# PEER second product: two of the sixteen output chunks accumulated in PSUM across groups, with `v_added` recounted

A Trainium2 kernel in raw Bass, reviewed for correctness before it was run.

## The reference

~~~python
import jax, jax.numpy as jnp
from jax import lax
import numpy as np
D_MODEL = 2048
BATCH = 1
SEQ = 512
DEPTH = 1
D_PLE = 256
RMS_EPS = 1e-6
POOL_WINDOWS = (2, 4, 8, 16)
N_POOL_GROUPS = 4
POOL_GROUP_DIM = 128
D_POOL = N_POOL_GROUPS * POOL_GROUP_DIM
N_HEADS = 12
QK_NOPE_DIM = 128
QK_ROPE_DIM = 64
QK_HEAD_DIM = QK_NOPE_DIM + QK_ROPE_DIM
V_HEAD_DIM = 128
Q_LORA_RANK = 512
KV_LORA_RANK = 512
D_ATTN = N_HEADS * V_HEAD_DIM
ROPE_THETA = 10000.0
Q_BLOCK = 128
D_MIX = D_POOL + D_ATTN
D_IN = D_POOL + Q_LORA_RANK + KV_LORA_RANK + QK_ROPE_DIM
PEER_HEADS = 8
PEER_N_KEYS = 128
PEER_N_EXPERTS = PEER_N_KEYS * PEER_N_KEYS
PEER_TOPK = 16
PEER_HALF_DIM = 128
PEER_QUERY_DIM = 2 * PEER_HALF_DIM
PEER_TOKEN_CHUNK = 128
PEER_V_SCALE = 0.5
kernel_name = "hymba_pool_mla_peer_block"
def rmsnorm(x, g):
    xf = x.astype(jnp.float32)
    y = xf * lax.rsqrt(jnp.mean(xf * xf, axis=-1, keepdims=True) + RMS_EPS)
    return (y * g.astype(jnp.float32)).astype(x.dtype)
def rope_tables(positions):
    inv_freq = ROPE_THETA ** (-jnp.arange(0, QK_ROPE_DIM, 2, dtype=jnp.float32) / QK_ROPE_DIM)
    ang = positions.astype(jnp.float32)[..., None] * inv_freq
    return jnp.cos(ang), jnp.sin(ang)
def apply_rope(x, cos, sin):
    half = x.shape[-1] // 2
    x1, x2 = x[..., :half], x[..., half:]
    c = cos.astype(x.dtype)
    s = sin.astype(x.dtype)
    return jnp.concatenate([x1 * c - x2 * s, x2 * c + x1 * s], axis=-1)
def pool_mixer(xp, pool_w, pool_scale):
    b, s, _ = xp.shape
    xg = xp.astype(jnp.float32).reshape(b, s, N_POOL_GROUPS, POOL_GROUP_DIM)
    csum = jnp.cumsum(xg, axis=1)
    t = jnp.arange(s)
    outs = []
    for gi, w in enumerate(POOL_WINDOWS):
        c = csum[:, :, gi]
        lag = jnp.pad(c[:, :s - w], ((0, 0), (w, 0), (0, 0)))
        cnt = jnp.minimum(t + 1, w).astype(jnp.float32)[None, :, None]
        outs.append((c - lag) / cnt - xg[:, :, gi])
    pooled = jnp.stack(outs, axis=2).astype(xp.dtype)
    mixed = jnp.einsum('bsgc,gcd->bsgd', pooled, pool_w).reshape(b, s, D_POOL)
    return mixed * pool_scale
def mla_attention(q_c, kv_c, k_r, q_norm_g, w_uq, kv_norm_g, w_ukv, cos, sin):
    b, s, _ = q_c.shape
    q = (rmsnorm(q_c, q_norm_g) @ w_uq).reshape(b, s, N_HEADS, QK_HEAD_DIM)
    q_nope = q[..., :QK_NOPE_DIM]
    q_rope = apply_rope(q[..., QK_NOPE_DIM:], cos[:, :, None], sin[:, :, None])
    kv = (rmsnorm(kv_c, kv_norm_g) @ w_ukv).reshape(b, s, N_HEADS, QK_NOPE_DIM + V_HEAD_DIM)
    k_nope = kv[..., :QK_NOPE_DIM]
    v = kv[..., QK_NOPE_DIM:]
    k_rope = apply_rope(k_r, cos, sin)
    scale = QK_HEAD_DIM ** -0.5
    outs = []
    for qb in range(s // Q_BLOCK):
        q0 = qb * Q_BLOCK
        kend = q0 + Q_BLOCK
        sc = (jnp.einsum('bqhd,bkhd->bhqk', q_nope[:, q0:kend], k_nope[:, :kend])
              + jnp.einsum('bqhr,bkr->bhqk', q_rope[:, q0:kend], k_rope[:, :kend]))
        sc = sc.astype(jnp.float32) * scale
        causal = jnp.arange(kend)[None, :] <= (q0 + jnp.arange(Q_BLOCK))[:, None]
        sc = jnp.where(causal, sc, jnp.float32(-1e30))
        pr = jax.nn.softmax(sc, axis=-1).astype(v.dtype)
        outs.append(jnp.einsum('bhqk,bkhd->bqhd', pr, v[:, :kend]))
    o = jnp.concatenate(outs, axis=1)
    return o.reshape(b, s, D_ATTN)
def peer_ffn(xn, wq, sub_keys, u, v):
    b, s, d = xn.shape
    t = b * s
    xt = xn.reshape(t, d)
    q = (xt @ wq).reshape(t, PEER_HEADS, 2, PEER_HALF_DIM)
    sc = jnp.einsum('thpc,hpnc->thpn', q, sub_keys).astype(jnp.float32)
    top_v, top_i = lax.top_k(sc, PEER_TOPK)
    kk = PEER_TOPK * PEER_TOPK
    cand_v = (top_v[:, :, 0, :, None] + top_v[:, :, 1, None, :]).reshape(t, PEER_HEADS, kk)
    cand_id = (top_i[:, :, 0, :, None] * PEER_N_KEYS + top_i[:, :, 1, None, :]).reshape(t, PEER_HEADS, kk)
    best_v, best_pos = lax.top_k(cand_v, PEER_TOPK)
    expert = jnp.take_along_axis(cand_id, best_pos, axis=-1)
    gate = jax.nn.softmax(best_v, axis=-1).astype(xn.dtype)
    n_chunks = t // PEER_TOKEN_CHUNK
    def chunk_fn(args):
        xc, ec, gc = args
        hc = jnp.einsum('cd,chkd->chk', xc, u[ec])
        ac = gc * jax.nn.gelu(hc)
        return jnp.einsum('chk,chkd->cd', ac, v[ec])
    out = lax.map(chunk_fn, (
        xt.reshape(n_chunks, PEER_TOKEN_CHUNK, d),
        expert.reshape(n_chunks, PEER_TOKEN_CHUNK, PEER_HEADS, PEER_TOPK),
        gate.reshape(n_chunks, PEER_TOKEN_CHUNK, PEER_HEADS, PEER_TOPK)))
    return out.reshape(b, s, d)
def setup_inputs(seed: int = 0) -> dict:
    key = jax.random.key(seed)
    ks = jax.random.split(key, 24)
    f32 = jnp.float32
    nrm = lambda k, shape, sc: jax.random.normal(k, shape, f32) * sc
    gain = lambda k, shape: 1.0 + 0.02 * jax.random.normal(k, shape, f32)
    L = DEPTH
    return {
        "x": jax.random.normal(ks[0], (BATCH, SEQ, D_MODEL), f32),
        "p": jax.random.normal(ks[1], (DEPTH, BATCH, SEQ, D_PLE), f32),
        "positions": jnp.broadcast_to(jnp.arange(SEQ, dtype=jnp.int32), (BATCH, SEQ)),
        "mix_norm_g": gain(ks[2], (L, D_MODEL)),
        "w_in": nrm(ks[3], (L, D_MODEL, D_IN), D_MODEL ** -0.5),
        "pool_w": nrm(ks[4], (L, N_POOL_GROUPS, POOL_GROUP_DIM, POOL_GROUP_DIM), POOL_GROUP_DIM ** -0.5),
        "pool_scale": gain(ks[5], (L, D_POOL)),
        "q_norm_g": gain(ks[6], (L, Q_LORA_RANK)),
        "w_uq": nrm(ks[7], (L, Q_LORA_RANK, N_HEADS * QK_HEAD_DIM), Q_LORA_RANK ** -0.5),
        "kv_norm_g": gain(ks[8], (L, KV_LORA_RANK)),
        "w_ukv": nrm(ks[9], (L, KV_LORA_RANK, N_HEADS * (QK_NOPE_DIM + V_HEAD_DIM)), KV_LORA_RANK ** -0.5),
        "w_o": nrm(ks[10], (L, D_MIX, D_MODEL), D_MIX ** -0.5),
        "ffn_norm_g": gain(ks[11], (L, D_MODEL)),
        "peer_wq": nrm(ks[12], (L, D_MODEL, PEER_HEADS * PEER_QUERY_DIM), D_MODEL ** -0.5),
        "peer_sub_keys": nrm(ks[13], (L, PEER_HEADS, 2, PEER_N_KEYS, PEER_HALF_DIM), PEER_HALF_DIM ** -0.5),
        "peer_u": nrm(ks[14], (L, PEER_N_EXPERTS, D_MODEL), D_MODEL ** -0.5),
        "peer_v": nrm(ks[15], (L, PEER_N_EXPERTS, D_MODEL), PEER_V_SCALE),
        "ple_norm_g": gain(ks[16], (L, D_MODEL)),
        "ple_w_gate": nrm(ks[17], (L, D_MODEL, D_MODEL), D_MODEL ** -0.5),
        "ple_w_proj": nrm(ks[18], (L, D_PLE, D_MODEL), D_PLE ** -0.5),
        "final_norm_g": gain(ks[19], (D_MODEL,)),
    }
def reference(x, p, positions, mix_norm_g, w_in, pool_w, pool_scale, q_norm_g, w_uq,
              kv_norm_g, w_ukv, w_o, ffn_norm_g, peer_wq, peer_sub_keys, peer_u, peer_v,
              ple_norm_g, ple_w_gate, ple_w_proj, final_norm_g):
    cos, sin = rope_tables(positions)
    h = x
    o1 = D_POOL
    o2 = o1 + Q_LORA_RANK
    o3 = o2 + KV_LORA_RANK
    for i in range(DEPTH):
        z = rmsnorm(h, mix_norm_g[i]) @ w_in[i]
        y_pool = pool_mixer(z[..., :o1], pool_w[i], pool_scale[i])
        y_attn = mla_attention(z[..., o1:o2], z[..., o2:o3], z[..., o3:],
                               q_norm_g[i], w_uq[i], kv_norm_g[i], w_ukv[i], cos, sin)
        h = h + jnp.concatenate([y_pool, y_attn], axis=-1) @ w_o[i]
        h = h + peer_ffn(rmsnorm(h, ffn_norm_g[i]), peer_wq[i], peer_sub_keys[i], peer_u[i], peer_v[i])
        gate = jax.nn.sigmoid(rmsnorm(h, ple_norm_g[i]) @ ple_w_gate[i])
        h = h + gate * (p[i] @ ple_w_proj[i])
    return rmsnorm(h, final_norm_g)
_drawn_inputs = setup_inputs
def setup_inputs(seed=0):
    import zlib
    import numpy as np
    out = dict(_drawn_inputs(seed))
    spreads = {}
    factors = {'pool_scale': 18.488,
     'q_norm_g': 5.738,
     'kv_norm_g': 4.477,
     'ple_norm_g': 64.0,
     'final_norm_g': 8.472,
     'ffn_norm_g': 5.907}
    for name, (base, spread) in spreads.items():
        noise = np.random.default_rng([zlib.crc32(name.encode()), seed]).standard_normal(out[name].shape)
        drawn = base * np.exp(spread * noise) if base else spread * noise
        out[name] = __import__('jax').numpy.asarray(drawn.astype(out[name].dtype))
    for name, factor in factors.items():
        out[name] = (out[name] * factor).astype(out[name].dtype)
    return out
~~~

## The kernel before

This version passed the check below.

Parts that the change does not touch are left out, as marked.

~~~python
from contextlib import ExitStack
import concourse.bass as bass
import numpy as np
from concourse import mybir
F32 = mybir.dt.float32
F32R = mybir.dt.float32r
BF16 = mybir.dt.bfloat16
U32 = mybir.dt.uint32
I32 = mybir.dt.int32
ALU = mybir.AluOpType
ACT = mybir.ActivationFunctionType
AX = mybir.AxisListType
P = 128
T = 512
D = 2048
DC = D // P
TC = T // P
EPS = 1e-6
HEADS = 12
LC = 512 // P
QK = 192
SCALE = QK ** -0.5
WINDOWS = (2, 4, 8, 16)
PH = 8
TOPK = 16
NK = 128
HK = PH * TOPK
TD = 352
TCD = TD // P + 1
TK = 32
D_PLE = 256
U_IN = 0
N_IN = 13
U_HEAD0 = U_IN + N_IN
HEAD_HALF = 6
U_V = U_HEAD0 + 1
N_V = HEADS // 4
U_HEAD = U_V + N_V - 1
U_WO = U_HEAD + HEADS
U_WQ = U_WO + DC
GROUP = 4
N_GROUPS = NK // GROUP
U_ALONE = U_WQ + 2 * PH + 2 * (PH - 1)
ALONE = 12
U_BLOCK = U_ALONE + ALONE
PAIRS = 4
PLAIN = ALONE - PAIRS
GATE_UNITS = ALONE - PLAIN + 7
U_PEER = U_WQ + 2 * PH + N_GROUPS
PER_GROUP = 7
N_PEER = PER_GROUP * N_GROUPS
U_PROJ = U_PEER + N_PEER
U_AHEAD = U_PEER + 1 + PER_GROUP
N_AHEAD = U_PROJ - U_AHEAD
U_GATE = U_PROJ + 2
C_IDENT, C_IOTA, C_MASK, C_DUP = 0, 128, 256, 384
C_GAIN = 512
G_MIX, G_FFN, G_PLE, G_FIN, G_Q, G_KV, G_POOL = (C_GAIN + o for o in (0, 16, 32, 48, 64, 68, 72))
N_GAIN = 76
TB = 32
N_TB = TD // TB
PUT_TB = P // TB
ONE_TB = N_TB - PUT_TB
OH = 8
N_OH = ONE_TB * TB // OH
RUN = 4
ROWS = HK
EARLY = 8
ROWS_B = TK
ALL_ROWS = ROWS + ROWS_B
G_DOT = 15
def build_block(nc, x_t, p_t, positions, gains, consts, rope_cols, pool_inv, w_in, pool_w, w_head, w_v,
                w_o, w_q, keys, u_t, u_rows, v_t, v, w_proj, w_gate, out_t):
    ctx = ExitStack()
    with ctx:
        base = (nc.sbuf_base + 63) // 64 * 64
        h_dram = nc.dram_tensor("spilled_scores", (N_GROUPS, P, TD), F32, kind="Internal").ap()
        g_dram = nc.dram_tensor("gate_matrix", (N_TB, P, NK, TB), F32, kind="Internal").ap()
        def at(name, offset, shape, dtype=F32):
            return nc.alloc_sbuf_tensor_at(name, shape, dtype, offset=base + offset)
        K = 1024
        raw_whole = at("raw_whole", 0, [P, 16, P])
        raw = [raw_whole[:, 8 * s:8 * s + 8, :] for s in range(2)]
        w_hi = [at(f"w_hi{s}", (8 + 8 * s) * K, [P, 16, P], F32R) for s in range(2)]
        w_lo = [at(f"w_lo{s}", (24 + 8 * s) * K, [P, 16, P], F32R) for s in range(2)]
        h_at, one, two, rest = 40 * K, 72 * K, 136 * K, 200 * K
        h = at("h", h_at, [P, DC, T])
        x1_hi = at("x1_hi", one, [P, DC, T], F32R)
        v_all = at("v_all", one, [P, DC, T])
        x1_lo = at("x1_lo", one + 32 * K, [P, DC, T], F32R)
        x2_hi = at("x2_hi", two, [P, DC, T], F32R)
        x2_lo = at("x2_lo", two + 32 * K, [P, DC, T], F32R)
        w_hi.append(x2_hi[:, :, TD:TD + P])
        w_lo.append(x2_lo[:, :, TD:TD + P])
        ident = at("ident", rest, [P, P])
        iota = at("iota", rest + 512, [P, P])
# ... lines 97 to 179 left out
        H = TD * 4
# ... lines 181 to 205 left out
        bank = [ctx.enter_context(nc.psum_tensor(f"bank{i}", [P, T], F32)) for i in range(8)]
        def sem(name):
            return ctx.enter_context(nc.semaphore(name))
# ... lines 209 to 303 left out
        PER_TOPK = 23
        ROPE_STEPS = 11
        ACC = DC + 1
        def a_slot(m, par):
            return m if m or not par else GROUP
        def head_block(j):
            return j if j < HEAD_HALF else j - HEAD_HALF + 8
        def chunk(tensor, n):
            if isinstance(n, int):
                return tensor[:, n, :]
            return tensor[:, bass.ds(n, 1), :].rearrange("p a t -> p (a t)")
# ... lines 315 to 319 left out
            if g < G_DOT:
                return 10 if g in (4, 8, 12) else 11
            return 10 if g % 3 == 0 else 11
        def row_positions(g):
            skipped = {2: (0, 1, 2, 3, 4, 5, 7, 9, 10), 10: (7,), 11: ()}[group_rows(g)]
            return tuple(p for p in range(11) if p not in skipped)
        def b_places(g):
            if g < 2:
                return ((), (8, 9))[g]
            return (3, 6, 9) if g in (3, 5, 7, 9, 16, 17) else (5, 8)
        def a_places(g):
            return tuple(n for n in range(group_rows(g)) if n not in b_places(g))
        def first_place(g):
            return EARLY + sum(group_rows(j) for j in range(g))
        def first_a(g):
            since, k = (0, EARLY) if g < G_DOT else (G_DOT, 0)
            return k + sum(len(a_places(j)) for j in range(since, g))
        def first_b(g):
            return sum(len(b_places(j)) for j in range(0 if g < G_DOT else G_DOT, g))
        assert first_place(G_DOT) == ALL_ROWS and first_place(N_GROUPS - 2) == 2 * ALL_ROWS
        assert first_a(N_GROUPS - 2) == ROWS and first_b(N_GROUPS - 2) == ROWS_B
        def peer_unit(g, k):
            return g * PER_GROUP + U_PEER + 1 + k
        def peer_slot(k, par):
            return (U_PEER + 1 + k + par) % 2
        def ahead_buffer(k, par):
            return (7 * par + k + 1) % 2
        def ahead_loaded(g, k, par):
            return 56 * g + (8 * (k - ahead_buffer(k, par)) - 40)
        raw_two = (raw_b, raw)
        whole_two = (raw_b_whole, raw_whole)
        U_SPARE = U_ALONE + 2
        def place(u, slot):
            if slot == 0 and isinstance(u, int) and U_SPARE <= u <= U_PEER:
                return 2
            return slot
        def by_blocks(tile):
            return tile[:, :].rearrange("p (b t) -> p b t", t=TB)
        def by_quarters(tile):
            return tile[:, 0:TD].rearrange("p (c r) -> p c r", c=4)
        def spilled(n):
            return n * GROUP + GROUP - 1
        def quarters_before(q):
            return (q + 1) * 4 * GATE_UNITS // N_OH
# ... lines 364 to 369 left out
        def _(sp):
            def load_unit(u, halves, parts=(0, 1)):
                for s in parts:
                    if not isinstance(u, int) or u > 0:
                        sp.wait_ge(lo_ready, 2 * u - 1 + s)
                    dst, src = halves(s)
                    sp.dma_start(dst, src).then_inc(raw_loaded[s], 16)
            def load_peer(g, k, par, table, n, first=False):
                if first:
                    return load_unit(peer_unit(g, k), packed(table, n))
# ... lines 380 to 385 left out
            for i in range(4):
                if i < 2:
                    load_unit(0, packed(w_in, 0), parts=(i,))
                if i == 0:
                    sp.dma_start(h[:, 0:1, :], x_t[:, 0:1, :]).then_inc(x_first, 16)
                c = max(4 * i, 1)
                sp.dma_start(h[:, c:4 * i + 4, :], x_t[:, c:4 * i + 4, :]).then_inc(x_in[i], 16)
            sp.dma_start(ident[:, :], consts[:, C_IDENT:C_IDENT + P]).then_inc(const_in, 16)
# ... lines 394 to 450 left out
            sp.wait_ge(gates_put, 16 * TOPK * PH)
            sp.wait_ge(spill_stored, 16 * N_GROUPS)
            def load_g(g, par):
                sp.dma_start(g_tile[par][:, :, :, :],
                             g_dram[:, :, bass.ds(g * GROUP, GROUP), :].rearrange("b j i t -> j b i t")
                             ).then_inc(g_in[par], 16)
                sp.dma_start(h_pre[par][:, :, :], by_quarters(h_dram[g])).then_inc(h_in[par], 16)
            def peer_group(g, par, first=False, last=False):
                if not first:
                    for m in range(1, GROUP - 1):
                        load_peer(g, m - 1, par, u_t, g * GROUP + m)
                if not first and not last:
                    sp.wait_ge(e_gated, GROUP * g)
                    load_g(g + 1, 1 - par)
                    load_peer(g, 2, par, u_t, (g + 1) * GROUP)
# ... lines 466 to 488 left out
            for a, b in zip((0,) + ends, ends):
                sp.wait_ge(fin_ready, b)
                sp.dma_start(out_t[:, a:b, :], proj[:, a:b, :]).then_inc(out_stored, 16)
            sp.wait_ge(out_stored, 16 * len(ends))
        @block.tensor
        def _(pe):
            def passes(out, blk, slot, m_hi, m_lo, first, last):
                pe.matmul(out, w_hi[slot][:, blk, :], m_hi, start=first, stop=False)
                pe.matmul(out, w_hi[slot][:, blk, :], m_lo, start=False, stop=False)
                return pe.matmul(out, w_lo[slot][:, blk, :], m_hi, start=False, stop=last)
            def half_in(u, s):
                pe.wait_ge(lo_ready, 2 * u + 1 + s)
            def unit(u, slot, out, x_hi, x_lo, before=None, quarter_done=None):
                for b in range(16):
                    if b % 8 == 0:
# ... lines 504 to 529 left out
            for _ in range(26):
                pe.matmul(bank[6][:, 0:P], ones[:, :], ones[:, :], start=True, stop=True)
            unit_x1(0, 0, 0, before=lambda b: pe.wait_ge(x1_ready, b + 1))
            unit_x1(1, 1, 1)
            unit_x1(2, 0, 2)
# ... lines 535 to 661 left out
            pe.wait_ge(h_ready, DC - 1)
            unit_x2(U_WQ, U_WQ % 2, 0, before=lambda b: pe.wait_ge(x2_ready, b + 1))
            pe.wait_ge(acc_step, ACC)
            pe.matmul(bank[7][:, :], ones[:, :], acc[:, :], start=True, stop=True).then_inc(stat_sum, 1)
# ... lines 666 to 684 left out
            def sparse_rows(i):
                if i >= 2:
                    pe.wait_ge(rows_out, i - 1)
                for n in (2 * i, 2 * i + 1):
                    pe.wait_ge(stage_ready, n + 1)
# ... lines 690 to 693 left out
            def sparse_rows_b(i):
# ... lines 695 to 697 left out
                else:
                    pe.wait_ge(rows_out, 4 + i - 1)
                for j in range(4):
                    mm = pe.transpose(bank[6 + i % 2][:, j * P:(j + 1) * P], stage_b[i % 2][:, j, :], ident[:, :])
# ... lines 702 to 729 left out
            for e in range(6, PLAIN):
                alone(e)
            def g_group(q, s, first=False):
                pe.wait_ge(oh_g, q + 1)
                for half in range(2):
                    out = bank[6 + half]
                    if not first:
                        pe.wait_ge(g_out, 2 * q - 1 + half)
                    for t in range(4):
# ... lines 739 to 763 left out
                pe.wait_ge(acc_added, 3)
                for c in range(DC):
                    mm = pe.matmul(bank[6][:, c * TK:(c + 1) * TK], row_acc_b[:, c * P:(c + 1) * P], fold[:, :],
                                   start=True, stop=True)
                mm.then_inc(acc_turned, 1)
            for i in range(GATE_UNITS):
                gate_unit(i)
            def first_product(u, slot, b, scaled):
                if scaled is not None:
                    pe.wait_ge(e_scaled, scaled)
                unit_dense(u, slot, b)
            def late_product(g, par, u, slot):
                half_in(u, 0)
                half_in(u, 1)
                for i, m in enumerate((0, 3, 1, 2)):
                    if i == 0:
                        pe.wait_ge(e_ready, GROUP * g + GROUP - 1)
                    elif i == 3:
                        pe.wait_ge(e_ready, GROUP * g + GROUP)
                    for c in range(4):
                        if i == 0:
                            pe.wait_ge(v_added, 16 * g - 3 + c)
                        a = a_slot(m, par)
                        mm = passes(bank[2 + c][:, 0:TD], 4 * m + c, slot, a_hi[a][:, :], a_lo[a][:, :], i == 0, i == 3)
                        if i == 3:
                            mm.then_inc(v_done if c < 3 else weights_used, 1)
            def second_product(g, par, q, u, slot, first=False):
                if q == 0:
                    pe.wait_ge(e_ready, GROUP * g + GROUP)
                half_in(u, 0)
                half_in(u, 1)
                for c in range(4):
                    if not (first and q == 0):
                        pe.wait_ge(v_added, 16 * g + 4 * q - 3 + c)
                    for m in range(GROUP):
                        a = a_slot(m, par)
                        mm = passes(bank[2 + c][:, 0:TD], 4 * m + c, slot, a_hi[a][:, :], a_lo[a][:, :],
                                    m == 0, m == GROUP - 1)
                    mm.then_inc(v_done if c < 3 else weights_used, 1)
            def peer_group(g, par, first=False, last=False, turn=False):
                for k, scaled in enumerate((g * GROUP, g * GROUP + 1, g * GROUP + 3)[:2 if last else 3]):
                    first_product(peer_unit(g, k), peer_slot(k, par), (1 + k + par) % 2,
                                  scaled=None if first and k == 0 else scaled)
                    if first and k != 1:
                        sparse_rows_b(k)
                        sparse_rows_b(k + 1)
                    if turn and k < 2:
                        if k == 0:
                            pe.wait_ge(row_done, 2 * ALL_ROWS)
                        turn_acc(2 * k)
                        turn_acc(2 * k + 1)
                    if turn and k == 2:
                        fold_acc_b()
                for q in range(4):
                    k = 3 + q - (1 if last else 0)
                    u, slot = peer_unit(g, k), place(peer_unit(g, k), peer_slot(k, par))
                    if last and q == 0:
                        late_product(g, par, u, slot)
                    else:
                        second_product(g, par, q, u, slot, first)
            peer_group(0, 0, first=True)
            peer_group(1, 1)
            with pe.Fori(1, N_GROUPS // 2 - 1) as g2:
                peer_group(2 * g2, 0)
                peer_group(2 * g2 + 1, 1)
            peer_group(N_GROUPS - 2, 0, turn=True)
            peer_group(N_GROUPS - 1, 1, last=True)
            pe.wait_ge(p_ready, 2)
            for n in range(DC):
                u, b = U_PROJ + n // 8, n % 8 * 2
                if n % 4 == 0:
                    half_in(u, n // 4 % 2)
                if n >= 8:
                    pe.wait_ge(dve_proj_out if n % 2 else act_proj_out, n // 2 - 3)
                elif 2 <= n < 6:
                    pe.wait_ge(v_added, 16 * N_GROUPS - 5 + n)
                for c in range(2):
                    mm = passes(bank[n % 8][:, :], b + c, u % 2, pt_hi[:, c, :], pt_lo[:, c, :], c == 0, c == 1)
                mm.then_inc(weights_used if n % 8 == 7 else proj_done, 1)
            pe.wait_ge(x3_ready, DC)
            pe.wait_ge(act_proj_out, DC // 4 + 1)
            pe.wait_ge(dve_proj_out, DC // 4 + 1)
            unit_x2(U_GATE, U_GATE % 2, 0)
            pe.wait_ge(dve_proj_out, DC // 2)
            pe.wait_ge(acc_step, 2 * ACC)
            pe.matmul(bank[7][:, :], ones[:, :], acc[:, :], start=True, stop=True).then_inc(stat_sum, 1)
            unit_x2(U_GATE + 1, (U_GATE + 1) % 2, 1)
            with pe.Fori(1, DC // 2 - 1) as i:
                for k in range(2):
                    pe.wait_ge(gate_pre, 2 * i + k - 1)
                    unit_x2(2 * i + k + U_GATE, (U_GATE + k) % 2, k)
            def column_sums(out, squares):
                for q in range(TC):
                    mm = pe.matmul(out[:, 2 * q:2 * q + 2], squares[:, q * P:(q + 1) * P], ones[:, 0:2],
                                   start=True, stop=True)
                mm.then_inc(stat_sum, 1)
            def sums_ahead(quarter):
# ... lines 861 to 874 left out
        def _(act):
            def hi(u, slot, halves=(0, 1), n=8, ahead=0):
                slot = place(u, slot)
                for s in halves:
                    act.wait_ge(raw_loaded[s], 16 * u + (16 - 16 * ahead))
                    if s == 0 and not (isinstance(u, int) and u < 2):
                        act.wait_ge(weights_used, u - 1)
                    act.activation(w_hi[slot][:, 8 * s:8 * s + n, :], raw[s][:, 0:n, :], ACT.Copy)\
                       .then_inc(hi_ready, 1)
            def hi_peer(g, k, par, halves=(0, 1), first=False):
                u, slot = peer_unit(g, k), peer_slot(k, par)
                if first:
# ... lines 887 to 1017 left out
            def spill(n, k, u):
# ... lines 1019 to 1021 left out
                act.wait_ge(weights_used, u + 1)
                act.activation(h_out[:, :], bank[4 + k][:, 0:TD], ACT.Copy).then_inc(spill_out, 1)
                act.wait_ge(spill_out, n + 1)
                act.dma_start(h_dram[n], h_out[:, :]).then_inc(spill_stored, 16)
# ... lines 1026 to 1052 left out
            def rows_evict(i):
                act.wait_ge(stage_used, 2 * i + 2)
                act.activation(x_rows[:, 4 * P * i:4 * P * (i + 1)], bank[6 + i % 2][:, :], ACT.Copy).then_inc(rows_out, 1)
            act.wait_ge(zeros_stored, 16 * 2 * PUT_TB)
            for n in range(4):
                rows_stage(n)
            for e in range(PLAIN):
# ... lines 1060 to 1075 left out
                if e == 1:
                    act.activation(stage[0][:, 0, :].rearrange("p (q t) -> p q t", t=TK),
                                   rinv[:, TD:TD + TK].unsqueeze(1).to_broadcast([P, 4, TK]), ACT.Copy).then_inc(stage_ready, 1)
                if e == 5:
                    def spread(i):
                        return bank[i][:, P:TD].rearrange("p (q t) -> p q t", t=OH).unsqueeze(3)\
                            .to_broadcast([P, N_OH, OH, RUN])
                    act.wait_ge(hk_turned, 3)
                    act.activation(hk_gate[:, :], bank[2][:, P:TD], ACT.Copy).then_inc(hk_ready, 1)
                    act.activation(hk_g[:, :, 0:OH, :], spread(2), ACT.Copy).then_inc(hk_ready, 1)
                    act.activation(iota_b[:, :, :].rearrange("p a r -> p (a r)"), iota[:, :], ACT.Copy).then_inc(hk_ready, 1)
# ... lines 1087 to 1122 left out
            def gate_set(q):
# ... lines 1124 to 1130 left out
                for i in range(GATE_UNITS):
                    if begun(i) == q:
                        hi_half(PLAIN + i + 1, 1)
                    if ended(i) == q and i < GATE_UNITS - 1:
                        spill_alone(PLAIN + i)
            act.wait_ge(expert_b_in, 16 * 8)
            rows_stage_b(0)
            for q in range(N_OH):
                gate_set(q)
            def rows_evict_b(i):
                act.wait_ge(stage_b_used, i + 1)
                if i == 0:
                    act.wait_ge(g_stored[0], 16 * ((ONE_TB + 1) // 2))
                    act.wait_ge(g_stored[1], 16 * (ONE_TB // 2))
                act.activation(x_rows_b[:, 4 * P * i:4 * P * (i + 1)], bank[6 + i % 2][:, :], ACT.Copy).then_inc(rows_out, 1)
            def gelu(j):
                act.wait_ge(e_scaled, j + 1)
                act.activation(h_g[:, :, :], by_blocks(h_s), ACT.Gelu_apprx_tanh).then_inc(e_gelu, 1)
            def gated_hi(j, a):
                act.wait_ge(e_gated, j + 1)
                act.activation(by_blocks(a_hi[a]), h_a[:, :, :], ACT.Copy).then_inc(e_hi, 1)
            def activate(j, a):
                gelu(j)
                gated_hi(j, a)
            def third_hi(c):
                act.wait_ge(v_added, 16 * (N_GROUPS - 1) + c + 1)
                act.wait_ge(acc_added, 5)
                act.activation(x2_hi[:, c, :], h[:, c, :], ACT.Copy,
                               scale=gain[:, G_PLE - C_GAIN + c:G_PLE - C_GAIN + c + 1]).then_inc(x3_hi_ready, 1)
                if c >= 2:
                    act.wait_ge(acc_step, ACC + c)
                act.activation(sq_h[c % 2][:, :], h[:, c, :], ACT.Square).then_inc(h3_sq, 1)
            def peer_group(g, par, first=False, last=False):
                p = g * GROUP + 1
                def between(k, j, a):
                    hi_peer(g, k, par, halves=(0,), first=first)
                    gelu(j)
                    hi_peer(g, k, par, halves=(1,), first=first)
                    gated_hi(j, a)
                if first:
                    act.wait_ge(row_done, EARLY)
                    hi_peer(g, 1, par, first=True)
                    act.wait_ge(g_stored[1], 16 * (ONE_TB // 2))
                    rows_stage_b(1)
                    act.wait_ge(g_done, 2 * (TB // OH) * ONE_TB)
                    gelu(0)
                    gated_hi(0, a_slot(0, par))
# ... lines 1178 to 1183 left out
                if first:
# ... lines 1185 to 1187 left out
                    rows_stage_b(3)
                if last:
                    activate(p + 2, a_slot(2, par))
                else:
# ... lines 1192 to 1196 left out
                for q in range(4):
                    if last and q == 3:
                        hi(U_PROJ, U_PROJ % 2, ahead=N_AHEAD)
                    elif last:
                        hi_peer(g, 3 + q, par)
                    elif q and not (first and q == 3):
                        hi_peer(g, 4 + q, par, first=first)
                    elif q:
                        hi_peer(1, 0, 1)
                    if last:
# ... lines 1207 to 1255 left out
        def _(dve):
            def lo(u, slot, halves=(0, 1), n=8):
                slot = place(u, slot)
                for s in halves:
                    dve.wait_ge(hi_ready, 2 * u + s + 1)
                    dve.tensor_tensor(w_lo[slot][:, 8 * s:8 * s + n, :], raw[s][:, 0:n, :],
                                      w_hi[slot][:, 8 * s:8 * s + n, :].bitcast(F32), ALU.subtract)\
                       .then_inc(lo_ready, 1)
            def lo_peer(g, k, par, halves=(0, 1), first=False):
                u, slot = peer_unit(g, k), peer_slot(k, par)
                if first:
# ... lines 1267 to 1273 left out
            def inverse(k, buf, n):
                dve.wait_ge(stat_sum, k + 1)
                dve.tensor_scalar(buf[:, :], bank[7][:, :], 1.0 / n, EPS, ALU.mult, ALU.add).then_inc(stat_var, 1)
                dve.wait_ge(stat_std, k + 1)
                dve.reciprocal(buf[:, :], buf[:, :]).then_inc(stat_inv, 1)
# ... lines 1279 to 1306 left out
            for i in range(1, 4):
                dve.wait_ge(x_added, 3 + i)
                dve.tensor_tensor(x_acc[0][:, :], x_acc[0][:, :], x_acc[i][:, :], ALU.add).then_inc(x_added, 1)
            lo(4, 0)
            inverse(0, rinv, D)
# ... lines 1312 to 1427 left out
            def acc_add(a, n, b, squares):
                dve.wait_ge(squares, n + 1)
                dve.wait_ge(acc_step, ACC * a + n + 1)
                dve.tensor_tensor(acc[:, :], acc[:, :], bank[b][:, :], ALU.add).then_inc(acc_step, 1)
            acc_clear()
            dve.wait_ge(x_again, 64)
            with dve.Fori(0, DC // 2) as i:
                for k in range(2):
                    n = 2 * i + k
                    lo(n + U_WO + 1, (U_WO + 1 + k) % 2)
                    dve.wait_ge(weights_used, n + U_WO + 1)
                    dve.tensor_tensor(chunk(h, n), bank[k][:, :], chunk(h, n), ALU.add).then_inc(h_ready, 1)
                    dve.wait_ge(x2_hi_ready, n + 1)
                    dve.scalar_tensor_tensor(chunk(x2_lo, n), chunk(h, n),
# ... lines 1442 to 1448 left out
            def step_by_step(done):
                k = [0]
                def step(ins, max_next=False):
                    k[0] += 1
                    ins.then_inc(topk_step, 1)
# ... lines 1454 to 1461 left out
            LOWEST = -3.0e38
# ... lines 1463 to 1569 left out
            def column(tensor, k):
                return tensor[:, k:k + 1] if isinstance(k, int) else tensor[:, bass.ds(k, 1)]
            def row_dot(k, b, loads, part_b=False):
                dve.wait_ge(row_in[b], 16 * loads)
                got = early_row[b] if isinstance(k, int) and k < EARLY and not part_b else row[b]
                dve.scalar_tensor_tensor(got[:, :], got[:, :], 1.0, (x_rows_b if part_b else x_rows)[:, :],
                                         ALU.mult, ALU.mult,
                                         accum_out=column(dots_b if part_b else dots, k)).then_inc(row_done, 1)
            def row_mix(k, b, loads, before, part_b=False):
                to = row_acc_b if part_b else row_acc
                dve.wait_ge(row_in[b], 16 * loads)
                dve.wait_ge(row_done, before)
                if isinstance(k, int) and k == 0:
                    dve.tensor_scalar(to[:, :], row[b][:, :], column(mix_b if part_b else mix, k), None, ALU.mult)\
                       .then_inc(row_done, 1)
                    return
                dve.scalar_tensor_tensor(to[:, :], row[b][:, :], column(mix_b if part_b else mix, k), to[:, :],
                                         ALU.mult, ALU.add).then_inc(row_done, 1)
            dve.wait_ge(rows_out, 4)
            for k in range(2):
                row_dot(k, k % 2, row_loads(k))
# ... lines 1591 to 1636 left out
            def scale(j, m, par, n, u=None, b=None):
                if m == GROUP - 1:
                    dve.wait_ge(h_in[par], 16 * n + 16)
                    dve.tensor_tensor(by_quarters(h_s), h_pre[par][:, :, :], by_quarters(rinv), ALU.mult)\
                       .then_inc(e_scaled, 1)
                    return
                dve.wait_ge(weights_used, u + 1)
                dve.tensor_tensor(h_s[:, :], bank[b][:, 0:TD], rinv[:, 0:TD], ALU.mult).then_inc(e_scaled, 1)
            def gate(j, m, par, n):
                dve.wait_ge(e_gelu, j + 1)
                dve.wait_ge(g_in[par], 16 * n + 16)
                dve.tensor_tensor(h_a[:, :, :], h_g[:, :, :], g_tile[par][:, :, m, :], ALU.mult).then_inc(e_gated, 1)
            def gated_lo(j, m, par):
                a = a_slot(m, par)
                dve.wait_ge(e_hi, j + 1)
                dve.tensor_tensor(by_blocks(a_lo[a]), h_a[:, :, :], by_blocks(a_hi[a]).bitcast(F32), ALU.subtract)\
                   .then_inc(e_ready, 1)
            def add_acc(i):
                dve.wait_ge(acc_turned, i + 1)
                hc = h[:, 4 * i:4 * i + 4, T - P:T]
                dve.tensor_tensor(hc, bank[6 + i % 2][:, :].rearrange("p (c k) -> p c k", k=P), hc, ALU.add)\
                   .then_inc(acc_added, 1)
            def add_acc_b():
                dve.wait_ge(acc_turned, 5)
                hc = h[:, :, TD:TD + TK]
                dve.tensor_tensor(hc, bank[6][:, :].rearrange("p (c k) -> p c k", k=TK), hc, ALU.add).then_inc(acc_added, 1)
            def peer_group(g, g2, par, first=False, last=False, rows=lambda position: None, turn=False):
                p = g * GROUP + 1
                def lo_half(k, s):
                    if last and k == 6:
                        lo(U_PROJ, U_PROJ % 2, halves=(s,))
                    elif first and k == 7:
                        lo_peer(1, 0, 1, halves=(s,))
                    else:
                        lo_peer(g, k, par, halves=(s,), first=first)
                def chain(j, m, m_par, n, k, row, u=None, b=None):
                    scale(j, m, m_par, n, u, b)
                    rows(row)
                    lo_half(k, 0)
                    gate(j, m, m_par, n)
                    lo_half(k, 1)
                    gated_lo(j, m, m_par)
                if first:
                    lo_half(1, 0)
                    lo_half(1, 1)
                    dve.wait_ge(g_done, 2 * (TB // OH) * ONE_TB)
                    scale(0, 0, par, g2, U_PEER, 0)
                    rows(0)
                    gate(0, 0, par, g2)
                    gated_lo(0, 0, par)
                    scale(p, 3, par, g2)
                    gate(p, 3, par, g2)
                    gated_lo(p, 3, par)
                    scale(p + 1, 1, par, g2, peer_unit(g, 0), (1 + par) % 2)
                    lo_half(2, 0)
                    lo_half(2, 1)
                    rows(1)
                    gate(p + 1, 1, par, g2)
                    gated_lo(p + 1, 1, par)
                    rows(2)
                else:
                    chain(p, 3, par, g2, 1, 0)
                    rows(1)
                    chain(p + 1, 1, par, g2, 2, 2, peer_unit(g, 0), (1 + par) % 2)
                if turn:
                    add_acc(0)
                    add_acc(1)
                if last:
                    scale(p + 2, 2, par, g2, peer_unit(g, 1), (2 + par) % 2)
                    gate(p + 2, 2, par, g2)
                    gated_lo(p + 2, 2, par)
                else:
                    chain(p + 2, 2, par, g2, 3, 3, peer_unit(g, 1), (2 + par) % 2)
                    rows(4)
                if turn:
                    add_acc(2)
                    add_acc(3)
                def add_v(q, c):
                    if c < 3:
                        dve.wait_ge(v_done, 12 * g + 3 * q + c + 1)
                    else:
                        dve.wait_ge(weights_used, peer_unit(g, 3 + q - (1 if last else 0)) + 1)
                    hc = h[:, 4 * q + c, 0:TD]
                    dve.tensor_tensor(hc, bank[2 + c][:, 0:TD], hc, ALU.add).then_inc(v_added, 1)
                for q in range(4):
                    k = 4 + q - (1 if last else 0)
                    chained = q == 0 and not last
                    if chained:
                        scale(p + 3, 0, 1 - par, g2 + par, peer_unit(g, 2), (3 + par) % 2)
                        rows(5)
                    else:
                        rows((5, 6, 8, 10)[q])
                    lo_half(k, 0)
                    add_v(q, 0)
                    if chained:
                        gate(p + 3, 0, 1 - par, g2 + par)
                    lo_half(k, 1)
                    add_v(q, 1)
                    if chained:
                        if first:
                            dve.wait_ge(g_first, 16)
                            dve.wait_ge(g_stored[0], 16 * ((ONE_TB + 1) // 2))
                        gated_lo(p + 3, 0, 1 - par)
                    elif q == 2:
                        rows(9)
                    elif q == 1:
                        rows(7)
                    add_v(q, 2)
                    if turn and q == 0:
                        add_acc_b()
                    add_v(q, 3)
                    if last:
                        for c in range(2 * q, 2 * q + 2):
                            third_lo(c)
# ... lines 1751 to 1755 left out
            def in_group(g, op_a, op_b):
                def row_at(position):
                    if position not in row_positions(g):
                        return
                    n = row_positions(g).index(position)
# ... lines 1761 to 1765 left out
            def dots_of(g):
# ... lines 1767 to 1769 left out
                def dot_b(s):
                    n = first_place(g) + b_places(g)[s]
                    if g == 1 and s == 0:
                        dve.wait_ge(rows_out, 8)
                    row_dot(first_b(g) + s, n % 4, row_loads(n), part_b=True)
                return in_group(g, dot_a, dot_b)
# ... lines 1776 to 1819 left out
            def gate_out(n, k, more=True):
# ... lines 1821 to 1826 left out
                dve.wait_ge(gate_mul, n + 1)
                dve.tensor_tensor(chunk(h, n), chunk(h, n), g_mul[:, :], ALU.add).then_inc(h_end, 1)
                if not isinstance(n, int) or n < DC - 1:
                    acc_add(2, n, 2 + k, end_sq)
# ... lines 1831 to 1853 left out
        def _(pool):
# ... lines 1855 to 1892 left out
            def load_row(n, index=None, table=None):
# ... lines 1894 to 1901 left out
                if before >= 0:
                    pool.wait_ge(row_done, before + 1)
                if index is None:
                    index, table = expert[:, n // TOPK, n % TOPK:n % TOPK + 1], u_rows
# ... lines 1906 to 1917 left out
            for hd in range(PH - 1):
                for k in range(TOPK):
                    put_gate_of(hd, k)
                    if hd == PH - 2 and k == TOPK // 2:
                        pool.wait_ge(rows_out, 4)
                        pool.wait_ge(weights_used, U_SPARE)
                        load_row(0)
# ... lines 1925 to 1944 left out
            for c in range(DC):
                pool.wait_ge(h3_sq, c + 1)
                pool.wait_ge(acc_step, ACC + c + 1)
                pool.tensor_tensor(acc[:, :], acc[:, :], sq_h[c % 2][:, :], ALU.add).then_inc(acc_step, 1)
def _units(w, rows, cols):
    return np.ascontiguousarray(w.reshape(rows, P, cols, P).transpose(2, 1, 0, 3))
# ... lines 1951 to 1960 left out
def _rope_columns():
    freq = np.float32(10000.0) ** (-np.arange(0, 64, 2, dtype=np.float32) / np.float32(64))
    phase = np.repeat(np.array([np.pi / 2, np.pi / 2, np.pi, 0.0]), 32)
    return np.stack([np.tile(freq, 4), phase, np.arange(P) // TB * float(P * NK * TB) + np.arange(P) % TB], 1).astype(np.float32)
# ... lines 1965 to 1967 left out
def kernel(x, p, positions, mix_norm_g, w_in, pool_w, pool_scale, q_norm_g, w_uq, kv_norm_g, w_ukv, w_o,
# ... lines 1969 to 2003 left out
    aps = {n: nc.dram_tensor(f"in_{n}", v.shape, mybir.dt.from_np(v.dtype), kind="ExternalInput").ap()
           for n, v in arrays.items()}
    out = nc.dram_tensor("out_t", (P, DC, T), F32, kind="ExternalOutput").ap()
# ... lines 2007 to 2010 left out
~~~

## The change

Each PEER group ends with sixteen products that VectorE adds into `h` one by one. Banks 6 and 7 are idle during groups 1 to 29, and in group 0 once ACT has evicted what `sparse_rows_b` puts there, so the chunks (q=1, c=3) and (q=3, c=3) now stay there and accumulate across all thirty groups, and VectorE adds each of them once, in group 29. This removes two VectorE adds from each of 29 groups. `adds_before`, `adds_until` and `free_bank` restate the `v_added` thresholds for groups with 14 or 16 adds, and the TensorE loop is shortened so that groups 28 and 29 are unrolled.

~~~diff
--- before.py
+++ after.py
@@ -68,8 +68,10 @@
 EARLY = 8
 ROWS_B = TK
 ALL_ROWS = ROWS + ROWS_B
 G_DOT = 15
+KEPT_GROUPS = N_GROUPS - 2
+KEPT = {1: 6, 3: 7}
 def build_block(nc, x_t, p_t, positions, gains, consts, rope_cols, pool_inv, w_in, pool_w, w_head, w_v,
                 w_o, w_q, keys, u_t, u_rows, v_t, v, w_proj, w_gate, out_t):
     ctx = ExitStack()
     with ctx:
@@ -337,8 +339,16 @@
         def first_b(g):
             return sum(len(b_places(j)) for j in range(0 if g < G_DOT else G_DOT, g))
         assert first_place(G_DOT) == ALL_ROWS and first_place(N_GROUPS - 2) == 2 * ALL_ROWS
         assert first_a(N_GROUPS - 2) == ROWS and first_b(N_GROUPS - 2) == ROWS_B
+        def kept(q, c):
+            return q in KEPT and c == 3
+        def adds_before(g):
+            if isinstance(g, int) and g >= KEPT_GROUPS:
+                return (16 - len(KEPT)) * KEPT_GROUPS + len(KEPT) + 16 * (g - KEPT_GROUPS)
+            return (16 - len(KEPT)) * g
+        def adds_until(g, q, c, keeping):
+            return adds_before(g) + 4 * q + c + 1 - (sum(k < q for k in KEPT) if keeping else 0)
         def peer_unit(g, k):
             return g * PER_GROUP + U_PEER + 1 + k
         def peer_slot(k, par):
             return (U_PEER + 1 + k + par) % 2
@@ -781,27 +791,40 @@
                     elif i == 3:
                         pe.wait_ge(e_ready, GROUP * g + GROUP)
                     for c in range(4):
                         if i == 0:
-                            pe.wait_ge(v_added, 16 * g - 3 + c)
+                            pe.wait_ge(v_added, adds_until(g - 1, 3, c, False))
                         a = a_slot(m, par)
                         mm = passes(bank[2 + c][:, 0:TD], 4 * m + c, slot, a_hi[a][:, :], a_lo[a][:, :], i == 0, i == 3)
                         if i == 3:
                             mm.then_inc(v_done if c < 3 else weights_used, 1)
-            def second_product(g, par, q, u, slot, first=False):
+            def free_bank(g, q, c, keeping, first):
+                before = [k for k in range(q) if not (keeping and kept(k, c))]
+                if before:
+                    pe.wait_ge(v_added, adds_until(g, before[-1], c, keeping))
+                elif not first:
+                    kept_before = isinstance(g, int) and g > KEPT_GROUPS
+                    last_q = max(k for k in range(4) if kept_before or not kept(k, c))
+                    pe.wait_ge(v_added, adds_until(g - 1, last_q, c, not kept_before))
+            def second_product(g, par, q, u, slot, first=False, keeping=True, ends=False):
                 if q == 0:
                     pe.wait_ge(e_ready, GROUP * g + GROUP)
                 half_in(u, 0)
                 half_in(u, 1)
                 for c in range(4):
-                    if not (first and q == 0):
-                        pe.wait_ge(v_added, 16 * g + 4 * q - 3 + c)
+                    holds = keeping and kept(q, c)
+                    if holds and first:
+                        pe.wait_ge(rows_out, 8)
+                    elif not holds:
+                        free_bank(g, q, c, keeping, first)
+                    out = bank[KEPT[q] if holds else 2 + c][:, 0:TD]
                     for m in range(GROUP):
                         a = a_slot(m, par)
-                        mm = passes(bank[2 + c][:, 0:TD], 4 * m + c, slot, a_hi[a][:, :], a_lo[a][:, :],
-                                    m == 0, m == GROUP - 1)
+                        mm = passes(out, 4 * m + c, slot, a_hi[a][:, :], a_lo[a][:, :],
+                                    m == 0 and (first or not holds), m == GROUP - 1 and (ends or not holds))
                     mm.then_inc(v_done if c < 3 else weights_used, 1)
-            def peer_group(g, par, first=False, last=False, turn=False):
+            def peer_group(g, par, first=False, last=False, turn=False, ends=False):
+                keeping = not (last or turn)
                 for k, scaled in enumerate((g * GROUP, g * GROUP + 1, g * GROUP + 3)[:2 if last else 3]):
                     first_product(peer_unit(g, k), peer_slot(k, par), (1 + k + par) % 2,
                                   scaled=None if first and k == 0 else scaled)
                     if first and k != 1:
@@ -819,14 +842,17 @@
                     u, slot = peer_unit(g, k), place(peer_unit(g, k), peer_slot(k, par))
                     if last and q == 0:
                         late_product(g, par, u, slot)
                     else:
-                        second_product(g, par, q, u, slot, first)
+                        second_product(g, par, q, u, slot, first, keeping, ends)
             peer_group(0, 0, first=True)
             peer_group(1, 1)
-            with pe.Fori(1, N_GROUPS // 2 - 1) as g2:
+            with pe.Fori(1, N_GROUPS // 2 - 2) as g2:
                 peer_group(2 * g2, 0)
                 peer_group(2 * g2 + 1, 1)
+            peer_group(N_GROUPS - 4, 0)
+            peer_group(N_GROUPS - 3, 1, ends=True)
+            pe.wait_ge(v_added, adds_before(KEPT_GROUPS))
             peer_group(N_GROUPS - 2, 0, turn=True)
             peer_group(N_GROUPS - 1, 1, last=True)
             pe.wait_ge(p_ready, 2)
             for n in range(DC):
@@ -835,9 +861,9 @@
                     half_in(u, n // 4 % 2)
                 if n >= 8:
                     pe.wait_ge(dve_proj_out if n % 2 else act_proj_out, n // 2 - 3)
                 elif 2 <= n < 6:
-                    pe.wait_ge(v_added, 16 * N_GROUPS - 5 + n)
+                    pe.wait_ge(v_added, adds_before(N_GROUPS) - 5 + n)
                 for c in range(2):
                     mm = passes(bank[n % 8][:, :], b + c, u % 2, pt_hi[:, c, :], pt_lo[:, c, :], c == 0, c == 1)
                 mm.then_inc(weights_used if n % 8 == 7 else proj_done, 1)
             pe.wait_ge(x3_ready, DC)
@@ -1152,9 +1178,9 @@
             def activate(j, a):
                 gelu(j)
                 gated_hi(j, a)
             def third_hi(c):
-                act.wait_ge(v_added, 16 * (N_GROUPS - 1) + c + 1)
+                act.wait_ge(v_added, adds_before(N_GROUPS - 1) + c + 1)
                 act.wait_ge(acc_added, 5)
                 act.activation(x2_hi[:, c, :], h[:, c, :], ACT.Copy,
                                scale=gain[:, G_PLE - C_GAIN + c:G_PLE - C_GAIN + c + 1]).then_inc(x3_hi_ready, 1)
                 if c >= 2:
@@ -1660,8 +1686,9 @@
                 dve.wait_ge(acc_turned, 5)
                 hc = h[:, :, TD:TD + TK]
                 dve.tensor_tensor(hc, bank[6][:, :].rearrange("p (c k) -> p c k", k=TK), hc, ALU.add).then_inc(acc_added, 1)
             def peer_group(g, g2, par, first=False, last=False, rows=lambda position: None, turn=False):
+                ends = g == KEPT_GROUPS - 1
                 p = g * GROUP + 1
                 def lo_half(k, s):
                     if last and k == 6:
                         lo(U_PROJ, U_PROJ % 2, halves=(s,))
@@ -1710,15 +1737,19 @@
                     rows(4)
                 if turn:
                     add_acc(2)
                     add_acc(3)
+                keeping = not (last or turn)
                 def add_v(q, c):
+                    if keeping and kept(q, c) and not ends:
+                        return
                     if c < 3:
                         dve.wait_ge(v_done, 12 * g + 3 * q + c + 1)
                     else:
                         dve.wait_ge(weights_used, peer_unit(g, 3 + q - (1 if last else 0)) + 1)
                     hc = h[:, 4 * q + c, 0:TD]
-                    dve.tensor_tensor(hc, bank[2 + c][:, 0:TD], hc, ALU.add).then_inc(v_added, 1)
+                    out = bank[KEPT[q] if keeping and kept(q, c) else 2 + c]
+                    dve.tensor_tensor(hc, out[:, 0:TD], hc, ALU.add).then_inc(v_added, 1)
                 for q in range(4):
                     k = 4 + q - (1 if last else 0)
                     chained = q == 0 and not last
                     if chained:
~~~

## The check

The check is the build for the chip, then a run in the instruction-level simulator with its race detector on. The run must end, and the outputs must be finite and agree with the reference within bounds. The ways it can end:

A. it passes
B. a data race: two accesses to the same memory (SBUF, PSUM or DRAM) that nothing orders, a PSUM bank conflict among them
C. a semaphore race: a wait that different increments can meet, or an increment or clear that is not ordered with a wait and can change what the wait sees
D. deadlock or hang: instructions wait on each other for ever, whether the build finds the cycle, the simulator stops, or the run times out
E. NaN or inf turns up in an output or on the way
F. wrong values: finite, but they differ from the reference by more than the check allows
G. a read of memory that was never written or still holds another tile's data, or an access out of bounds
H. the build refuses the kernel: no space, an operand or instruction that the hardware rules do not allow, or a check of the builder such as low-precision accumulation
I. the chip stops the program with an error

## The review, before the run

**Banks 6 and 7.** Their earlier user in group 0 is `sparse_rows_b`, evicted by ACT with `rows_out`. The first kept product waits with `pe.wait_ge(rows_out, 8)`, which covers all four plus four evictions. The b evictions must not sit behind ACT's `hi_peer(0, 6)`, which needs the q=1 product. Those lines are not shown, but the natural place is before the q loop, so the deadlock risk is small.

Groups 1 to 29 use only banks 0 and 1 for first products and 2 to 5 for unkept second products. `turn_acc` and `fold_acc_b` come in group 30, behind `pe.wait_ge(v_added, adds_before(KEPT_GROUPS))`.

**Accumulation flags.** `start` is set only for m=0 of group 0, and `stop` only in group 29. Nothing else writes these banks between, so their written-bits stay set. Safe.

**Operands a_hi and a_lo.** Dropping `add_v(3, 3)` removes VectorE's direct wait for the end of q=3. The next chain still runs `lo_half(1, 0)` before `gated_lo`. That waits on `hi_ready`, and ACT's `weights_used >= u-1` for unit (g+1, 1) means unit (g, 6) is finished. ACT's own `gated_hi` follows the same wait. Safe.

**`v_added` in groups 0 to 28.** There are 14 adds per group: q=0 gives 1–4, q=1 gives 5–7, q=2 gives 8–11, q=3 gives 12–14. `adds_until` yields the same numbers. The carry-over wait is also right: for c=3, `last_q` is 2 and the threshold is 14(g-1)+11; for c<3 it is 14(g-1)+12+c.

**Groups 30 and 31, and what follows.** `adds_before(30)` is 14·30+2 = 422, `adds_before(31)` is 438 and `adds_before(32)` is 454. `late_product`, `third_hi` and the projection waits agree with 16 adds per group. The loop covers groups 2 to 27, then 28 and 29 as integers. VectorE's row tables need integer `g`, so `ends` should be true there for group 29.

**`v_added` inside group 29: the least trustworthy place.** VectorE has `ends` true, so `add_v(1, 3)` is executed in its normal place as the eighth add of the group. From there the order is that of a 16-add group: (2,c) is add 9+c, which brings the total to 406+9+c.

TensorE still calls `free_bank` with `keeping=True` for this group; `ends` is passed only to the `stop` flag. For q=3 and c<3, `before[-1]` is 2. `adds_until(29, 2, c, True)` is then 406+8+c+1-1 = 414+c, while the add that frees the bank is number 415+c. Each of the three waits is one short:

- c=0, bank 2: waits for 414, met by the add from bank 6; needs 415.
- c=1, bank 3: waits for 415, met by add (2,0); needs 416.
- c=2, bank 4: waits for 416, met by add (2,1); needs 417.

Another edge could close this. `half_in(u, 1)` for unit (29, 6) waits for `lo_half(6, 1)`, which VectorE issues after `add_v(2, 0)` and before `add_v(2, 1)`. That can cover bank 2 through VectorE's program order. Nothing covers banks 3 and 4: `add_v(2, 1)`, `rows(9)` and `add_v(2, 2)` all come after it, and TensorE has no other wait on VectorE there.

So TensorE's `start=True` write of bank 3 (and of bank 4) for q=3 is unordered with VectorE's read of the q=2 product from the same bank. The PSUM page of the Trainium skill also counts such an overlap on one bank and quadrant as a collision. Timing may often hide it, with twelve matmuls per bank against short adds, but a detector that follows semaphores sees no order.

**Numerics.** An fp32 sum over thirty groups in PSUM is no worse than the adds it replaces.

Chances: A 8%, B 82%, C 2%, D 4%, E 0.5%, F 2%, G 0.5%, H 0.5%, I 0.5%.
Forecast: B.

## The result

The version failed with a data race.

~~~text
PsumBankConflict: PSUM bank conflict (core 0): PE WRITE(bank3) and the earlier DVE READ(bank3) both use PSUM bank 3, partitions 0-31, and nothing orders them: the earlier instruction is DVE instruction #2889 and engine PE is only synchronized with DVE instructions through #2888. Two engines may not access one 2048-byte PSUM bank within the same 32-partition quadrant at the same time, reads included and whether or not their bytes overlap (here partitions 0-127 on DVE and 0-127 on PE): the bank is one single-ported RAM per partition and the hardware does not arbitrate. On trn2 the NEFF runs to completion and NRT reports TRAINIUM_NC_ERROR_TYPE_PSUM_COLLISION (NRT_EXEC_COMPLETED_WITH_ERR, code 1004), a colliding read can return corrupted data and a colliding Activation or DVE write is mostly dropped; measured for every pairing of a PE write, an Activation read or write and a DVE read or write in one block, clean across quadrants and across banks. Order the two with a semaphore wait, or put them on different banks. (neuron-cc's scheduler fences such pairs, in a pass concourse does not run; Tile serializes the accesses to each PSUM bank.)
Prior Instruction I-14649 : DVE TensorTensor wait:S[v_done]>=356 out=[dt.float32@h_54_set+4608:[[8192, 128], [1, 352]]] in=[dt.float32@bank3_set:[[512, 128], [1, 352]], dt.float32@h_54_set+4608:[[8192, 128], [1, 352]]] op=AluOpType.add  update:S[v_added]++1
Current Instruction I-7115 :  PE Matmult wait:S[v_added]>=415 out=[dt.float32@bank3_set:[[512, 128], [1, 352]]] in=[dt.float32r@a_hi4_170_set:[[352, 128], [1, 352]], dt.float32r@w_hi0_50_set+128:[[2048, 128], [1, 128]]] start_tensor_calc=True stop_tensor_calc=False tile_size=(128, 128) tile_position=(0, 0) 
~~~

## The repair

A later version passed the same check. Against the failing version:

~~~diff
--- before.py
+++ after.py
@@ -341,19 +341,20 @@
         assert first_place(G_DOT) == ALL_ROWS and first_place(N_GROUPS - 2) == 2 * ALL_ROWS
         assert first_a(N_GROUPS - 2) == ROWS and first_b(N_GROUPS - 2) == ROWS_B
         def kept(q, c):
             return q in KEPT and c == 3
         def adds_before(g):
             if isinstance(g, int) and g >= KEPT_GROUPS:
                 return (16 - len(KEPT)) * KEPT_GROUPS + len(KEPT) + 16 * (g - KEPT_GROUPS)
             return (16 - len(KEPT)) * g
         def adds_until(g, q, c, keeping):
-            return adds_before(g) + 4 * q + c + 1 - (sum(k < q for k in KEPT) if keeping else 0)
+            left_out = keeping and not (isinstance(g, int) and g == KEPT_GROUPS - 1)
+            return adds_before(g) + 4 * q + c + 1 - (sum(k < q for k in KEPT) if left_out else 0)
         def peer_unit(g, k):
             return g * PER_GROUP + U_PEER + 1 + k
         def peer_slot(k, par):
             return (U_PEER + 1 + k + par) % 2
         def ahead_buffer(k, par):
             return (7 * par + k + 1) % 2
         def ahead_loaded(g, k, par):
             return 56 * g + (8 * (k - ahead_buffer(k, par)) - 40)
         raw_two = (raw_b, raw)
~~~

## Why

**The fault.** Group 29 is counted in two ways. On VectorE it performs all sixteen adds: `if keeping and kept(q, c) and not ends:` does not return there, because `ends = g == KEPT_GROUPS - 1` is true. TensorE still treats it as a group with two adds left out. `peer_group(N_GROUPS - 3, 1, ends=True)` hands `ends` to `second_product` only for the `stop` flag. `keeping = not (last or turn)` stays true, and `free_bank` calls `adds_until(g, before[-1], c, keeping)`, which subtracts one for the kept chunk (1, 3).

**The arithmetic.** `adds_before(29)` is 14·29 = 406. VectorE's adds in group 29 then number:
- q=0: 407 to 410
- q=1: 411 to 414, where 414 is the kept chunk from bank 6
- q=2: 415 to 418
- q=3: 419 to 422

For q=3, c=1, `before` is [0, 1, 2], so TensorE waits for 406 + 8 + 1 + 1 − 1 = 415. That is the add from bank 2. The read of bank 3 is add 416.

**The message fits.** The PE matmul waits for `S[v_added]>=415`, writes bank 3 with `start_tensor_calc=True`, and reads `a_hi4`, the slot `a_slot(0, 1)` returns. The DVE add waits for `S[v_done]>=356`, which is 12·29 + 3·2 + 1 + 1. Its `h` offset 4608 is chunk 9 (4608 / 512), so q=2, c=1. The wait names the add before the one it needs.

**Why bank 3 comes first.** The q=3 wait for bank 2 is also one short: 414 against 415. There `half_in(u, 1)` for unit (29, 6) helps. It needs the low half from `lo_half(6, 1)`, which VectorE issues after `add_v(2, 0)` and before `add_v(2, 1)`. Instruction #2888, the last one the tool counts as ordered, sits directly before the add and agrees with that half.

By the same count bank 4 is unordered as well: 416 against 417. The report stops at the first pair, so bank 4 is read from the code and not shown by a run.

**The repair.** The line `left_out = keeping and not (isinstance(g, int) and g == KEPT_GROUPS - 1)` and its use in the return expression give group 29 its sixteen-add count. The q=3 waits become 415, 416 and 417, each the number of the add that last reads the bank. This is a cure: TensorE now waits for that read to complete, and the later version passed.

Groups 0 to 28 keep their thresholds. A register-held `g` inside `Fori` fails the `isinstance` test, and the loop covers only groups 2 to 27, so 29 is always a plain integer. The q=1 and q=2 waits of group 29 name adds that have no kept chunk of that group before them, and its q=0 waits use the count of group 28, so their numbers do not move.

The entry waits of group 30 also change, for instance from 418 + c to 419 + c for c below 3. They were short too, but harmless. TensorE has already passed `pe.wait_ge(v_added, adds_before(KEPT_GROUPS))`, which is 422, the last add of group 29. No line of the repair is unrelated.

**Not settled.** The run does not show whether a product was overwritten before it was added, or whether the outputs would have been wrong.

## On a chip

It could do harm if the two accesses overlap or change order: the PSUM page of the Trainium skill and the tool message say a TensorE write and a VectorE read in one bank and quadrant raise a collision error with status 1004 and can corrupt the read, and a late VectorE add could also pick up the next chunk's product. How often they would overlap is not shown; TensorE has twelve matmuls on bank 2 to run before it reaches bank 3, which may hide it.

## The review in hindsight

The forecast of B was right, and the review named the cause, the numbers and the bank. The deciding step was to count group 29 separately on each engine: "VectorE has `ends` true, so `add_v(1, 3)` is executed in its normal place as the eighth add of the group", set against a `free_bank` still called with `keeping=True`. It then looked for another edge and found that `half_in(u, 1)` covers bank 2 only, which agrees with the first report being on bank 3 at 415.

There is one small gap. The review checked the waits of `late_product`, `third_hi` and the projection after group 29 but not the `free_bank` entry waits of group 30, which are one short in the same way. They are closed by the explicit wait for 422, which the review quoted for a different purpose.

## What to carry to other kernels

When some iterations stop signalling a counting semaphore, recount every threshold against the signals actually issued, and give the iteration that flushes the deferred work a count of its own. Here the flushing group signalled sixteen times while its waits used the rule for fourteen, and a wait one short does not itself order the read it was meant for. If a short wait seems covered by another edge, check each bank separately: a wait through the weight halves ordered bank 2 but not bank 3.
